# A change to a kernel

A Trainium2 kernel in Tile. Each change is traced through the code before it is run; then its result is given, and at the end why.

## The inputs

From the reference program:

~~~python
D_MODEL = 1024
BATCH = 1
SEQ = 1024
DEPTH = 1
ATTN_WIDTH = D_MODEL // 2
ATTN_HEAD_DIM = 64
ATTN_QK_DIM = ATTN_HEAD_DIM // 2
ATTN_HEADS = ATTN_WIDTH // ATTN_HEAD_DIM
POOL_WIDTH = D_MODEL // 4
POOL_WINDOWS = (2, 4, 8, 16)
POOL_GROUPS = len(POOL_WINDOWS)
POOL_GROUP_DIM = POOL_WIDTH // POOL_GROUPS
CONV_WIDTH = D_MODEL // 4
CONV_GROUPS = 4
CONV_K = 3
MIX_WIDTH = ATTN_WIDTH + POOL_WIDTH + CONV_WIDTH
IN_WIDTH = 3 * ATTN_WIDTH + POOL_WIDTH + 3 * CONV_WIDTH
D_FF = ((8 * D_MODEL // 3 + 255) // 256) * 256
Q_BLOCK = 128
EPS = 1e-6
kernel_name = "hymba_style_diffattn_pool_shortconv_encoder"
_drawn_inputs = setup_inputs
def setup_inputs(seed: int = 0) -> dict:
    key = jax.random.key(seed)
    ks = jax.random.split(key, 20)
    f32 = jnp.float32
    n = lambda k, shape, s: jax.random.normal(k, shape, f32) * s
    return {
        "x": n(ks[0], (BATCH, SEQ, D_MODEL), 1.0),
        "c": n(ks[1], (BATCH, D_MODEL), 1.0),
        "w_ada": n(ks[2], (DEPTH, D_MODEL, 6 * D_MODEL), D_MODEL ** -0.5),
        "b_ada": n(ks[3], (DEPTH, 6 * D_MODEL), 0.02),
        "g_mix": 1.0 + n(ks[4], (DEPTH, D_MODEL), 0.1),
        "w_in": n(ks[5], (DEPTH, D_MODEL, IN_WIDTH), D_MODEL ** -0.5),
        "lambda_q1": n(ks[6], (DEPTH, ATTN_QK_DIM), 0.1),
        "lambda_k1": n(ks[7], (DEPTH, ATTN_QK_DIM), 0.1),
        "lambda_q2": n(ks[8], (DEPTH, ATTN_QK_DIM), 0.1),
        "lambda_k2": n(ks[9], (DEPTH, ATTN_QK_DIM), 0.1),
        "g_subln": 1.0 + n(ks[10], (DEPTH, ATTN_WIDTH), 0.1),
        "w_pool": n(ks[11], (DEPTH, POOL_GROUPS, POOL_GROUP_DIM, POOL_GROUP_DIM), POOL_GROUP_DIM ** -0.5),
        "pool_scale": 1.0 + n(ks[12], (DEPTH, POOL_WIDTH), 0.1),
        "conv_w": n(ks[13], (DEPTH, CONV_K, CONV_WIDTH), 0.5),
        "w_out": n(ks[14], (DEPTH, MIX_WIDTH, D_MODEL), MIX_WIDTH ** -0.5),
        "g_ffn": 1.0 + n(ks[15], (DEPTH, D_MODEL), 0.1),
        "w_gate_up": n(ks[16], (DEPTH, D_MODEL, 2 * D_FF), D_MODEL ** -0.5),
        "w_down": n(ks[17], (DEPTH, D_FF, D_MODEL), D_FF ** -0.5),
        "g_final": 1.0 + n(ks[18], (D_MODEL,), 0.1),
    }
def setup_inputs(seed=0):
    import zlib
    import numpy as np
    out = dict(_drawn_inputs(seed))
    spreads = {}
    factors = {'lambda_q1': 8.0, 'lambda_k1': 8.0, 'lambda_q2': 6.15, 'lambda_k2': 8.0}
    for name, (base, spread) in spreads.items():
        noise = np.random.default_rng([zlib.crc32(name.encode()), seed]).standard_normal(out[name].shape)
        drawn = base * np.exp(spread * noise) if base else spread * noise
        out[name] = __import__('jax').numpy.asarray(drawn.astype(out[name].dtype))
    for name, factor in factors.items():
        out[name] = (out[name] * factor).astype(out[name].dtype)
    return out
~~~

## The kernel

This version passes the check below. Parts that the changes do not touch are left out, as marked.

~~~python
from collections import deque
from contextlib import ExitStack
import concourse.bass as bass
import concourse.tile as tile
from concourse import mybir
from concourse._compat import with_exitstack
F32 = mybir.dt.float32
F32R = mybir.dt.float32r
I32 = mybir.dt.int32
BF16 = mybir.dt.bfloat16
AF = mybir.ActivationFunctionType
ALU = mybir.AluOpType
AX = mybir.AxisListType
PSUM = bass.MemoryType.PSUM
DRAM = bass.MemoryType.DRAM
P = 128
S = 1024
D = 1024
NK = D // P
NH = 8
DQ = 32
DV = 64
DFF = 2816
NF = DFF // P
EPS = 1e-6
LAMBDA_INIT = 0.8 - 0.6
QSCALE = DQ ** -0.5
# ... lines 28 to 34 stand in the diff
    ctx: ExitStack,
    tc: tile.TileContext,
    x, w_ada1, w_ada2, b_ada, w_in, w_pool, w_out, w_gate_up, w_down, g_final,
    vecs, lams4, k_tab, k_diag, k_kb, k_qb,
    out,
):
    nc = tc.nc
    x = x[0]
    out = out[0]
    w_out, w_down, w_pool = w_out[0], w_down[0], w_pool[0]
    f = lambda ap: ap.bitcast(F32)
    const = ctx.enter_context(tc.tile_pool(name="const", bufs=1))
    dram = ctx.enter_context(tc.tile_pool(name="dram", bufs=1, space=DRAM))
    wst = ctx.enter_context(tc.tile_pool(name="wst", bufs=2))
    small = ctx.enter_context(tc.tile_pool(name="small", bufs=4))
    qk_dram = {(a, j): dram.tile([2, P, S], F32R, name=f"{a}_dram{j}") for a in "qk" for j in range(4)}
    x1_dram = dram.tile([8, P, D], F32, name="x1_dram")
    gt_dram = dram.tile([2, D], F32, name="gt_dram")
    t_dram = dram.tile([3, P, 4, S // 2], F32, name="t_dram")
    a_dram = dram.tile([7, NF // 2, P, S // 2], F32, name="a_dram")
    y_dram = dram.tile([NK, P, S], F32, name="y_dram")
    est = ExitStack()
    early = est.enter_context(tc.tile_pool(name="early", bufs=1))
    ist = ExitStack()
    init = ist.enter_context(tc.tile_pool(name="init", bufs=1))
# ... lines 60 to 74 left out
    amul = const.tile([P, 2, NK], F32, name="amul")
    gs8 = early.tile([P, 4], F32, name="gs8")
    neglam = early.tile([P, 1], F32, name="neglam")
    psM = ctx.enter_context(tc.tile_pool(name="psM", bufs=2, space=PSUM))
    psS = est.enter_context(tc.tile_pool(name="psS", bufs=2, space=PSUM))
    psT = est.enter_context(tc.tile_pool(name="psT", bufs=2, space=PSUM))
    hst = ExitStack()
    hpool = hst.enter_context(tc.tile_pool(name="hpool", bufs=1, side="right"))
    hh = [hpool.tile([P, S], F32R, tag=f"hh{k}", name=f"hh{k}") for k in range(NK)]
    hl = [hpool.tile([P, S], F32R, tag=f"hl{k}", name=f"hl{k}") for k in range(NK)]
    def inv_sqrt(dst, v, eng):
        n = v.shape[1]
        i = small.tile([P, 8], I32, tag="ni", name="ni")[:, :n]
        t = small.tile([P, 8], F32, tag="nt", name="nt")[:, :n]
        nc.vector.tensor_scalar(i, v.bitcast(I32), 1, None, op0=ALU.arith_shift_right)
        nc.vector.tensor_scalar(dst.bitcast(I32), i, -1.0, float(0x5F3759DF), op0=ALU.mult, op1=ALU.add)
        for _ in range(3):
            eng.tensor_tensor(t, dst, dst, op=ALU.mult)
            if eng is nc.vector:
                eng.scalar_tensor_tensor(t, t, -0.5, v, op0=ALU.mult, op1=ALU.mult)
                eng.scalar_tensor_tensor(dst, t, 1.5, dst, op0=ALU.add, op1=ALU.mult)
                continue
            eng.tensor_tensor(t, t, v, op=ALU.mult)
            eng.tensor_scalar(t, t, -0.5, 1.5, op0=ALU.mult, op1=ALU.add)
            eng.tensor_tensor(dst, dst, t, op=ALU.mult)
    RS = float(2 ** 26)
    def inv_rms(dst, s, b):
        w = small.tile([P, 4], F32, tag="nw", name="nw")
        v, nv, h = w[:, 0:1], w[:, 1:2], w[:, 2:3]
        i = w[:, 3:4].bitcast(I32)
        ts = nc.vector.tensor_scalar
        ts(v, s, RS / D, b, op0=ALU.mult, op1=ALU.add)
        ts(i, v.bitcast(I32), 1, None, op0=ALU.arith_shift_right)
        ts(dst.bitcast(I32), i, -1.0, float(0x5F3759DF), op0=ALU.mult, op1=ALU.add)
        ts(nv, v, -1.0, None, op0=ALU.mult)
        for c in (3.0, 12.0, 768.0):
            ts(h, dst, dst, nv, op0=ALU.mult, op1=ALU.mult)
            ts(dst, h, c, dst, op0=ALU.add, op1=ALU.mult)
    def gemv_rows(pt, wt, j0, nj):
        for j in range(j0, j0 + nj):
            q = 32 * (j % 4)
            nc.tensor.matmul(pt[q:q + 32, :], cz[:, j, :], wt[:, j - j0, :],
                             start=(j < 4), stop=(j >= 4), tile_position=(0, q))
    def row_cols(pc, rows):
        for i in range(4):
            nc.tensor.transpose(pc[:, i * P:(i + 1) * P], rows[:, i * P:(i + 1) * P], ident)
        cols = small.tile([P, 4], F32, tag="cols", name="cols")
# ... lines 122 to 127 left out
    def prep(src, hi_eng, lo_eng, pool=wst, bufs=2):
        raw = pool.tile([P, NK, P], F32, tag="raw", name="raw", bufs=bufs)
        nc.sync.dma_start(raw, src)
        hi = pool.tile([P, NK, P], F32R, tag="hi", name="whi", bufs=bufs)
        lo = pool.tile([P, NK, P], F32R, tag="lo", name="wlo", bufs=bufs)
        for a, b in ((0, 4), (4, 8)):
            if hi_eng is nc.scalar:
                nc.scalar.copy(hi[:, a:b], raw[:, a:b])
            else:
                hi_eng.tensor_copy(hi[:, a:b], raw[:, a:b])
            lo_eng.tensor_tensor(lo[:, a:b], raw[:, a:b], f(hi[:, a:b]), op=ALU.subtract)
        return hi, lo
    pq = psS.tile([P, S], F32, tag="S", name="pq")
    pk = psS.tile([P, S], F32, tag="S", name="pk")
    with ExitStack() as st:
        sx = st.enter_context(tc.tile_pool(name="sx", bufs=1))
        sw = st.enter_context(tc.tile_pool(name="sw", bufs=2))
        xt, wad = [], {}
        def load_x(u):
            for t in range(4 * u, 4 * u + 4, 2):
                a = sw.tile([P, 2, D], F32, tag="wada", name="x2", bufs=9)
                for i in range(2):
                    nc.sync.dma_start(a[:, i], x[(t + i) * P:(t + i + 1) * P, :])
                    xt.append(a[:, i])
# ... lines 152 to 159 left out
        w0.append(prep(w_in[4], nc.scalar, nc.vector))
# ... lines 161 to 168 left out
        xT = sx.tile([P, NK, S], F32, name="xT")
        sqd = sx.tile([P, S], F32, name="sqd")
        def x_root(t0, n):
            sl = slice(t0, t0 + n)
            for t in range(t0, t0 + n):
                nc.scalar.activation(sqd, xt[t], AF.Square, accum_out=ss[:, t:t + 1])
            nc.vector.tensor_scalar(rs[:, sl], ss[:, sl], 1.0 / D, EPS, op0=ALU.mult, op1=ALU.add)
            inv_sqrt(rs2[:, sl], rs[:, sl], nc.vector)
        def x_tile(t):
            nc.vector.tensor_scalar(xt[t], xt[t], rs2[:, t:t + 1], None, op0=ALU.mult)
            for g, (pool, tag) in enumerate(((psM, "mm"), (psT, "pt"))):
                pt = pool.tile([P, 512], F32, tag=tag, name="ptx")
                for k in range(4):
                    nc.tensor.transpose(pt[:, k * P:(k + 1) * P], xt[t][:, (4 * g + k) * P:(4 * g + k + 1) * P], ident)
                dst = xT[:, 4 * g:4 * g + 4, t * P:(t + 1) * P]
                src = pt.rearrange("p (k n) -> p k n", n=P)
                if g == 0:
                    nc.scalar.copy(dst, src)
# ... lines 187 to 190 left out
            pgs[q] = pt = psT.tile([P, 512], F32, tag="pt", name="pg")
# ... lines 192 to 199 left out
            cols = row_cols(psT.tile([P, 512], F32, tag="pt", name="pc"), rows)
# ... lines 201 to 247 left out
    sst = ExitStack()
    sp_ = sst.enter_context(tc.tile_pool(name="sp", bufs=1, side="right"))
    def proj_steps(w, done):
        hi, lo = w
        pp = []
        for half in range(2):
            pp.append(psM.tile([P, 512], F32, tag="mm", name=f"pp{half}"))
# ... lines 255 to 264 left out
        th = sp_.tile([P, S], F32R, tag="pU", name="qkh", bufs=1)
# ... lines 266 to 285 left out
    def vdone(pair):
        def fn(pp):
# ... lines 288 to 290 left out
            def late():
                vn = ap.tile([P, NK, P], F32, tag="vn", name="vn", bufs=2)
                for u in range(2):
                    pt = psM.tile([P, 512], F32, tag="mm", name="ptv")
# ... lines 295 to 301 left out
    def ystore(idx, ap_, lo=0, n=S):
        nc.sync.dma_start(y_dram[idx, :, lo:lo + n], ap_)
    def pooldone(ci):
        def fn(pp):
            W = 1040
            U = sp_.tile([P, W], F32, tag="pU", name="pU", bufs=1)
            A = sp_.tile([P, W], F32, tag="pA", name="pA", bufs=1)
            B = sp_.tile([P, W], F32, tag="pB", name="pB", bufs=1)
# ... lines 310 to 331 left out
            def late():
                for u in range(2):
                    pt = psM.tile([P, 512], F32, tag="mm", name="ptp")
                    nc.tensor.matmul(pt, wp, U[:, 8 + u * 512:8 + (u + 1) * 512], start=True, stop=True)
                    ys = ap.tile([P, 512], F32, tag="ysf", name="ys", bufs=1)
# ... lines 337 to 339 left out
            return late
        return fn
    cv = {}
    def conv_c(ci):
        def fn(pp):
            cs = sp_.tile([P, S], F32, tag="pA", name="cs", bufs=1)
            for u in range(2):
                nc.scalar.copy(cs[:, u * 512:(u + 1) * 512], pp[u])
            cv["c"] = cs
        return fn
    def conv_x(ci):
        def fn(pp):
            U = sp_.tile([P, 1026], F32, tag="pU", name="cU", bufs=1)
            nc.gpsimd.memset(U[:, 0:1], 0.0)
            nc.gpsimd.memset(U[:, 1025:1026], 0.0)
            for u in range(2):
                nc.vector.tensor_tensor(U[:, 1 + u * 512:1 + (u + 1) * 512], pp[u],
                                        cv["c"][:, u * 512:(u + 1) * 512], op=ALU.mult)
            t = sp_.tile([P, S], F32, tag="pB", name="ct", bufs=1)
            w = lambda i: vcol[:, 70 + 2 * i + ci:71 + 2 * i + ci]
            nc.scalar.activation(t, U[:, 0:1024], AF.Copy, scale=w(0))
            nc.vector.scalar_tensor_tensor(t, U[:, 1:1025], w(1), t, op0=ALU.mult, op1=ALU.add)
            nc.vector.scalar_tensor_tensor(t, U[:, 2:1026], w(2), t, op0=ALU.mult, op1=ALU.add)
            cv["t"] = t
        return fn
    def conv_b(ci):
        def fn(pp):
            for u in range(2):
                ys = ap.tile([P, 512], F32, tag="ysf", name="ysc", bufs=1)
                nc.vector.tensor_tensor(ys, pp[u], cv["t"][:, u * 512:(u + 1) * 512], op=ALU.mult)
                ystore(6 + ci, ys, u * 512, 512)
        return fn
    ada_rows = {}
    def ada_steps(n, u, wt):
        pt = psM.tile([P, 512], F32, tag="mm", name="pga")
        for j in range(4):
            q = 32 * j
            nc.tensor.matmul(pt[q:q + 32, :], cz[:, 4 * u + j, :], wt[:, j, :],
                             start=True, stop=True, tile_position=(0, q))
        yield GEMV_US
        if u == 0:
            ada_rows[n] = sp_.tile([P, 512], F32, tag="rows", name="rows2", bufs=1)
            nc.scalar.copy(ada_rows[n], pt)
            return None
        rows = ada_rows[n]
        nc.vector.tensor_tensor(rows, rows, pt, op=ALU.add)
        def late():
            if 6 <= n < 10:
                mod_cols(rows, n, psM, "mm")
            else:
                pb = psM.tile([P, 512], F32, tag="mm", name="pb")
                nc.tensor.matmul(pb[0:1, :], ones, rows, start=True, stop=True)
                r1 = ap.tile([P, 512], F32, tag="ysf", name="row1", bufs=1)
                nc.scalar.copy(r1[0:1, :], pb[0:1, :])
                nc.sync.dma_start(gt_dram[n // 6:n // 6 + 1, (n % 2) * 512:(n % 2) * 512 + 512], r1[0:1, :])
        return late
    def ada_load(n, u):
        wt = sp_.tile([P, 4, 512], F32, tag="wad", name="wada2", bufs=1)
        nc.sync.dma_start(wt, w_ada2[n - 4, u])
        return wt
    yn, ctxs = {}, {}
    def qk(u, p):
        h, qb = u // 8, u % 8
        if qb % 4 == 0 and p == 0:
            ctxs[u // 4] = {"zt": small.tile([P, 2, 4], F32, tag="zt", name="zt"), "dt": []}
        zt = ctxs[u // 4]["zt"]
        slot = qb % 4
        Q, K = stacks[("q", h)], stacks[("k", h)]
        qs = slice(qb * P, (qb + 1) * P)
        sp = psS.tile([P, S], F32, tag="S", name="sp")
# ... lines 410 to 414 left out
        nm = small.tile([P, 1], F32, tag="nm", name="nm")
        nc.vector.tensor_reduce(nm, sp, axis=AX.X, op=ALU.max, negate=True)
        e = ap.tile([P, S], F32, tag="E", name="E", bufs=5)
        nc.scalar.activation(e, sp, AF.Exp, bias=nm, accum_out=zt[:, p, slot:slot + 1])
        ctxs[u // 4].setdefault(slot, []).append(e)
    def combine_e(u):
        cx = ctxs[u // 4]
        slot = u % 4
        zt, E = cx["zt"], cx[slot]
        r = small.tile([P, 1], F32, tag="r", name="r")
        nc.vector.reciprocal(r, zt[:, 1, slot:slot + 1])
        nr = small.tile([P, 1], F32, tag="nr", name="nr")
        nc.vector.scalar_tensor_tensor(nr, zt[:, 0, slot:slot + 1], neglam, r, op0=ALU.mult, op1=ALU.mult)
        nc.vector.scalar_tensor_tensor(E[0], E[1], nr, E[0], op0=ALU.mult, op1=ALU.add)
    def transpose_e(u, g):
        cx = ctxs[u // 4]
        slot = u % 4
        E = cx[slot]
        if slot % 2 == 0 and g == 0:
            cx["dt"].append(ap.tile([P, NK, 256], F32, tag="dt", name="dt", bufs=2))
        dt = cx["dt"][-1]
        pt = psT.tile([P, 512], F32, tag="pt", name="ptd")
        for t in range(4):
            kc = 4 * g + t
            nc.tensor.transpose(pt[:, t * P:(t + 1) * P], E[0][:, kc * P:(kc + 1) * P], ident)
        nc.scalar.copy(dt[:, 4 * g:4 * g + 4, (slot % 2) * P:(slot % 2 + 1) * P],
                       pt.rearrange("p (a b) -> p a b", b=P))
    def tail_av(w):
        h = w // 2
        cx = ctxs[w]
        vn = vnat[h // 2]
        c0 = (h % 2) * DV
        po = psT.tile([P, 512], F32, tag="pt", name="po")
        for kc in range(NK):
            for sub in range(2):
                nc.tensor.matmul(po[sub * 64:sub * 64 + 64, :256], vn[:, kc, c0:c0 + DV],
                                 cx["dt"][sub][:, kc, :], start=(kc == 0), stop=(kc == NK - 1),
                                 tile_position=(0, sub * 64))
        oT = ap.tile([P, 256], F32, tag="oT", name="oT", bufs=2)
        nc.scalar.copy(oT, po[:, :256])
        cx["oT"] = oT
    def tail_norm(w):
# ... lines 457 to 459 left out
        pn = psT.tile([P, 512], F32, tag="pt", name="pn")
# ... lines 461 to 463 left out
        nc.scalar.copy(o4.rearrange("p (s j) d -> p s j d", s=2),
# ... lines 465 to 467 left out
        ms = small.tile([P, 4], F32, tag="ms", name="ms")
        nc.vector.tensor_reduce(ms, sq, axis=AX.X, op=ALU.add)
        z2 = small.tile([P, 4], F32, tag="z2", name="z2")
        nc.vector.scalar_tensor_tensor(z2, zt[:, 0, :], EPS, zt[:, 0, :], op0=ALU.mult, op1=ALU.mult)
        vv = small.tile([P, 4], F32, tag="vv", name="vv")
        nc.vector.scalar_tensor_tensor(vv, ms, 1.0 / DV, z2, op0=ALU.mult, op1=ALU.add)
        rr = small.tile([P, 4], F32, tag="rr", name="rr")
        inv_sqrt(rr, vv, nc.vector)
        key = (h // 2, w % 2)
        if key not in yn:
            yn[key] = ap.tile([P, 4, P], F32, tag="yn", name="yn", bufs=2)
        c0 = (h % 2) * DV
        nc.vector.tensor_tensor(yn[key][:, :, c0:c0 + DV], o4,
                                rr.unsqueeze(2).to_broadcast([P, 4, DV]), op=ALU.mult)
    def tail_y(w):
        h = w // 2
        if h % 2 == 0:
            return
        pair, win = h // 2, w % 2
        yt = yn[(pair, win)]
        py = psT.tile([P, 512], F32, tag="pt", name="py")
        for b in range(4):
            nc.tensor.transpose(py[:, b * P:(b + 1) * P], yt[:, b, :], ident)
        ys = ap.tile([P, 512], F32, tag="ysa", name="ysa", bufs=1)
        nc.scalar.activation(ys, py, AF.Copy, scale=gs8[:, pair:pair + 1])
        ystore(pair, ys, win * 512, 512)
    def job(fc, done):
        def load():
            with tc.high_priority(PRIO_LOAD):
                return prep(w_in[fc], nc.scalar, nc.vector)
        def fin(pp):
            with tc.high_priority(PRIO_DONE):
                return done(pp)
        return load, (lambda w: proj_steps(w, fin))
    def ada_job(n, u):
        return (lambda: ada_load(n, u)), (lambda w: ada_steps(n, u, w))
    def gate_bc(r, gt):
        n = 2 + 3 * r
        m = wst.tile([P, D], F32, tag="lo", name="m_bc")
        nc.sync.dma_start(gt, b_ada[0:1, n * D:(n + 1) * D].to_broadcast([P, D]))
        nc.sync.dma_start(m, gt_dram[r:r + 1, :].to_broadcast([P, D]))
        nc.vector.tensor_tensor(gt, gt, m, op=ALU.add)
        return gt
    jobs = [job(8, vdone(0))]
    for j in range(1, 4):
        jobs.append(job(j, lambda pp, j=j: spill(j, "q", pp, QSCALE)))
        jobs.append(job(4 + j, lambda pp, j=j: spill(j, "k", pp, 1.0)))
        if j < 3:
            jobs.append(job(11 + j, pooldone(j - 1)))
        jobs.append(job(8 + j, vdone(j)))
    for ci in range(2):
        jobs.append(job(16 + ci, conv_c(ci)))
        jobs.append(job(18 + ci, conv_x(ci)))
        jobs.append(job(14 + ci, conv_b(ci)))
    n_proj = len(jobs)
# ... lines 523 to 537 stand in the diff
        if state["next"] is None and jobs:
            load, gen = jobs.popleft()
            state["next"] = gen(load())
    def step():
        if state["cur"] is None:
            feed()
            state["cur"], state["next"] = state["next"], None
            if state["cur"] is None:
                if state["late"]:
                    state["late"].popleft()[1]()
                    return True
                return False
            feed()
        try:
            prog[0] += next(state["cur"])
            for x in list(state["late"]):
                x[0] -= 1
                if x[0] == 0:
                    state["late"].remove(x)
                    x[1]()
        except StopIteration as e:
            state["cur"] = None
# ... lines 560 to 596 stand in the diff
    load_stack(0, "k")
    NU = NH * 8
    for _ in range(PRE_STEPS):
        step()
    base = prog[0]
    def pump(c):
        goal = base + (fill_us - base) * c / FILL_END
        while prog[0] < goal and step():
# ... lines 605 to 611 stand in the diff
        if live:
            h = u // 8
            if u % 8 == 0 and h + 1 < NH:
                while ("k", (h + 1) // 2) not in spilled:
                    step()
                load_stack(h + 1, "q")
                load_stack(h + 1, "k")
            with tc.high_priority(PRIO_SCORE):
                qk(u, 0)
        with tc.high_priority(PRIO_SCORE):
            if 0 <= b < NU:
                combine_e(b)
        pump(u + 0.25)
        with tc.high_priority(PRIO_TAIL):
            if b % 4 == 0 and b >= 4 and b // 4 <= 2 * NH:
                tail_av(b // 4 - 1)
                prog[0] += AV_US
        if live:
            pump(u + 0.5)
# ... lines 631 to 641 stand in the diff
        with tc.high_priority(PRIO_TAIL):
            if b % 4 == 1 and b >= 5:
# ... lines 644 to 665 stand in the diff
    fst = ExitStack()
    fp = fst.enter_context(tc.tile_pool(name="fp", bufs=1))
    psB = ctx.enter_context(tc.tile_pool(name="psB", bufs=1, space=PSUM))
    bm = {n: [fp.tile([P, 4, H], F32R, name=f"{n}{x}") for x in "hl"] for n in ("b11", "b21", "b22", "t1")}
    def split(hi, lo, raw, eng=nc.vector):
        nc.scalar.copy(hi, raw)
        return eng.tensor_tensor(lo, raw, f(hi), op=ALU.subtract)
    def bank():
        return psB.tile([P, H], F32, tag="g", name="g", bufs=6)
    wt, bk = {}, {}
    def w_raw(fi, up):
        raw = (gq if up else wst).tile([P, NK, P], F32, tag="raw", name="raw", bufs=1 if up else 2)
        nc.sync.dma_start(raw, w_gate_up[NF * up + fi])
        return raw
    def w_pair(pool, th, tl, raw, n=NK, bufs=2):
        hi = pool.tile([P, n, P], F32R, tag=th, name=th, bufs=bufs)
        lo = pool.tile([P, n, P], F32R, tag=tl, name=tl, bufs=bufs)
        split(hi, lo, raw)
        return hi, lo
    def w_first(fi):
        g = w_raw(fi, 0)
        wt[fi] = {"g": g, "a1": w_pair(wst, "hi", "lo", g)}
    def w_up(fi):
        wt[fi]["u"] = w_raw(fi, 1)
    def w_s12(fi):
        w = wt[fi]
        g, u = w["g"], w["u"]
        a = gr.tile([P, NK, P], F32, tag="sr", name="s12", bufs=2)
        nc.gpsimd.tensor_tensor(a[:, 0:4], u[:, 0:4], u[:, 4:8], op=ALU.add)
        nc.vector.tensor_tensor(a[:, 4:8], a[:, 0:4], g[:, 0:4], op=ALU.subtract)
        w["s2"] = a[:, 4:8]
        w["s12"] = w_pair(gr, "h2", "l2", a)
    def w_s34(fi):
        w = wt[fi]
        g, u = w["g"], w["u"]
        b = gr.tile([P, NK, P], F32, tag="sr", name="s34", bufs=2)
        nc.gpsimd.tensor_tensor(b[:, 0:4], g[:, 0:4], u[:, 0:4], op=ALU.subtract)
        nc.vector.tensor_tensor(b[:, 4:8], g[:, 4:8], w["s2"], op=ALU.subtract)
        w["s34"] = w_pair(gq, "h3", "l3", b, bufs=1)
    def w_a22(fi):
        w, u = wt[fi], wt[fi]["u"]
        w["a22"] = w_pair(gp, "h4", "l4", u[:, 4:8], 4, 1)
    def prod(ps, w, k0, b, first, last, cs=slice(0, H)):
        hi, lo = w
        bh, bl = bm[b]
        for k in range(4):
            for i, (x, y) in enumerate(((hi, bh), (lo, bh), (hi, bl))):
                nc.tensor.matmul(ps[:, cs], x[:, k0 + k, :], y[:, k, cs],
                                 start=(first and k == 0 and i == 0), stop=(last and k == 3 and i == 2))
    def full(w, k0, b):
        ps = bank()
        prod(ps, w, k0, b, True, True)
        return ps
    with ExitStack() as st:
        op = st.enter_context(tc.tile_pool(name="op", bufs=1))
# ... lines 721 to 754 stand in the diff
                    nc.scalar.activation(ht[:, k, :], pt[:, b * P:(b + 1) * P], AF.Identity,
                                         scale=amul[:, 1, k:k + 1], bias=modc[:, 24 + k:25 + k])
            hts[t] = ht
            if t < 4:
                cs = slice(t * P, (t + 1) * P)
                for n, raw in (("b11", ht[:, 0:4]), ("b21", ht[:, 4:8])):
                    split(bm[n][0][:, :, cs], bm[n][1][:, :, cs], raw)
            else:
                combine(t - 4)
        def combine(j):
# ... lines 765 to 796 stand in the diff
        gq = gst.enter_context(tc.tile_pool(name="gq", bufs=1, side="right"))
        gt2 = gr.tile([P, D], F32, name="gt2")
        w_up(0)
# ... lines 800 to 821 stand in the diff
    gp = fst.enter_context(tc.tile_pool(name="gp", bufs=1))
    ev = {}
    def tmp(n):
        return gp.tile([P, H], F32, tag=n, name=n)
    def add(d, a, b, op=ALU.add):
        nc.vector.tensor_tensor(d, a, b, op=op)
    def add_p(d, a, b, op=ALU.add):
        nc.gpsimd.tensor_tensor(d, a, b, op=op)
    def s1(fi, ps=None):
        w = wt[fi]
        e = ev[fi] = {n: tmp(n) for n in ("t0", "c11", "x", "p5")}
        ps = ps or (full(w["a1"], 0, "b11"), full(w["a1"], 4, "b21"))
        nc.scalar.copy(e["t0"], ps[0])
        add(e["c11"], e["t0"], ps[1])
        nc.scalar.activation(e["c11"], e["c11"], AF.Silu)
    def s2(fi):
        w, e = wt[fi], ev[fi]
        act = gp.tile([P, S], F32, tag="act", name="act", bufs=2)
        c12, c22 = act[:, :H], act[:, H:]
        nc.scalar.copy(e["p5"], full(w["s12"], 0, "t1"))
        add(e["x"], e["t0"], full(w["s12"], 4, "t2"))
        add(c12, e["x"], full(w["s34"], 4, "b22"))
        add_p(c12, c12, e["p5"])
        nc.scalar.activation(c12, c12, AF.Silu)
        add(e["x"], e["x"], full(w["s34"], 0, "t3"))
        add_p(c22, e["x"], e["p5"])
        add_p(c22, c22, c12, ALU.mult)
        add(e["x"], e["x"], full(w["a22"], 0, "t4"))
        add(c12, e["c11"], e["x"], ALU.mult)
        m = fi // 2
        if fi % 2 == 0:
# ... lines 853 to 855 left out
        a11, a21 = ev["a"][:, :H], ev["a"][:, H:]
        nc.sync.dma_start(a_dram[1, m], c12)
        nc.sync.dma_start(a_dram[2, m], c22)
        ss = gp.tile([P, 3, H], F32, tag="ss", name="ss")
        add_p(ss[:, 0], a21, c22)
        add_p(ss[:, 1], ss[:, 0], a11, ALU.subtract)
        add_p(ss[:, 2], c12, ss[:, 1], ALU.subtract)
        add_p(a21, a11, a21, ALU.subtract)
# ... lines 864 to 866 left out
    for fi in range(NF):
        s1(fi, bk.get(fi))
        s2(fi)
        if fi == 0:
            w_up(1)
            w_s12(1)
            w_s34(1)
            w_a22(1)
        if fi + 2 < NF:
            w_first(fi + 2)
            w_up(fi + 2)
            w_s12(fi + 2)
            w_s34(fi + 2)
            w_a22(fi + 2)
    gate_bc(1, gt2)
    gst.close()
    NM = NF // 2
    wd = w_down.rearrange("(m two p) n -> two p m n", two=2, p=P)
    B, late = {}, deque()
    def a_in(i, m, n):
        if i:
            raw = B["rq"].tile([P, 2, H], F32, tag="araw", name="araw", bufs=3)[:, :n]
        else:
            raw = gr.tile([P, 2, H], F32, tag="sr", name="araw", bufs=2)[:, :n]
        B["in"] = nc.sync.dma_start(raw, a_dram[i, m:m + n].rearrange("m p n -> p m n"))
        return raw
    def pair(pool, th, tl, raw, n):
        if n < 2:
            hi, lo = (B["rq"].tile([P, 1, H], F32R, tag="1" + t, name="s" + t) for t in (th, tl))
        else:
            hi, lo = (pool.tile([P, 2, H], F32R, tag=t, name="s" + t, bufs=2) for t in (th, tl))
        B["lo"] = split(hi, lo, raw)
        return hi, lo
    def b_load(dst, i, j, m, n):
        nc.sync.dma_start(dst, wd[i, :, m:m + n, j * H:(j + 1) * H])
    def down_mm(acc, t, i, a, b, first, last):
        (ah, al), (dh, dl) = a, b
        ts_ = slice(t * P, (t + 1) * P)
        for c, (x, y) in enumerate(((ah, dh), (al, dh), (ah, dl))):
            nc.tensor.matmul(acc, x[:, i, ts_], y[:, i], start=first and c == 0, stop=last and c == 2)
    ms = [(m, min(2, NM - m)) for m in range(0, NM, 2)]
    def down(ai, get, acc, done=None, nt=0):
        held = []
        for m, n in ms:
            a = a_in(ai, m, n)
            b = get(m, n)
            ops = pair(gr, "h2", "l2", a, n), pair(wst, "hi", "lo", b, n)
            left = (NM - m + 1) // 2
            for _ in range(-(-len(late) // left)):
                late.popleft()()
            if m + 2 * nt >= NM:
                held.append((m, n, ops))
# ... lines 919 to 928 left out
    def banks(lo):
        if lo:
            return [psM.tile([P, H], F32, tag="mm", name="acc") for _ in range(2)] + [bank(), bank()]
        return [bank() for _ in range(4)]
    def open_blocks():
        fst.close()
        rp = ctx.enter_context(tc.tile_pool(name="rp", bufs=1))
        rq = B["rq"] = ctx.enter_context(tc.tile_pool(name="rq", bufs=1, side="right"))
        for n in ("11", "21"):
            B[n] = rp.tile([P, NM, H], F32, name="b" + n)
        rp = ctx.enter_context(tc.tile_pool(name="rp2", bufs=1))
        B["22"] = rp.tile([P, NM, H], F32, name="b22")
        B["12"] = rq.tile([P, NM, H], F32, name="b12")
        B["ca"] = rp.tile([P, 4, D], F32, name="ca")
        B["u"] = rq.tile([P, 4, H], F32, name="u")
        B["g"] = rp.tile([P, D], F32, name="gfin")
        B["sq"] = rq.tile([P, H], F32, name="sq")
# ... lines 946 to 952 left out
    def get_t2(m, n):
        with tc.issue_after(B["lo"].ins):
            add(blk("22", m, n), blk("22", m, n), blk("12", m, n), ALU.subtract)
            add(blk("11", m, n), blk("22", m, n), blk("11", m, n), ALU.subtract)
        return blk("22", m, n)
    def get_t1(m, n):
        with tc.issue_after(B["lo"].ins):
            add(blk("21", m, n), blk("22", m, n), blk("21", m, n), ALU.subtract)
# ... lines 961 to 965 left out
    def pre_12(m, n):
# ... lines 967 to 969 left out
        add(blk("12", m, n), blk("12", m, n), blk("11", m, n), ALU.subtract)
# ... lines 971 to 977 left out
    def get_11(m, n):
        if m == 2:
            open_blocks()
        if m < 2:
            raw = wst.tile([P, 2, H], F32, tag="raw", name="rawd")[:, :n]
        else:
            raw = blk("11", m, n)
# ... lines 985 to 995 left out
    ca, us, ssq = B["ca"], B["u"], B["ssq"]
# ... lines 997 to 1125 left out
        for ci in range(2):
# ... lines 1127 to 1134 left out
def kernel(**inputs):
# ... lines 1136 to 1142 left out
    for name, a in _arrays(inputs).items():
        arrays[f"in_{name}_dram"] = a
        args.append(nc.dram_tensor(f"in_{name}_dram", a.shape, _mybir.dt.from_np(a.dtype), kind="ExternalInput").ap())
    for i, (shape, dtype) in enumerate(_OUTS):
        dt = _mybir.dt.from_np(_np.dtype(dtype))
        args.append(nc.dram_tensor(f"out_{i}_dram", shape, dt, kind="ExternalOutput").ap())
# ... lines 1149 to 1152 left out
~~~

## The check

Each version is built for the chip and then run in the instruction-level simulator with its race detector on. The run must end, and the outputs must be finite and agree with the reference within bounds. A version can fail by a data race, a semaphore race, a deadlock, NaN or inf, wrong values, a read of memory that it has not written, or a refusal by the build. The simulator fills memory that was never written with NaN and refuses most reads of bytes that still belong to an earlier tile. Tile gives a tile its slot at its first write; tiles of one tag take their slots in the order in which the code first writes them, while other ready work may be reordered; a deadlock over slots is found when the kernel is built.

## Change 1, to the kernel above

~~~diff
--- before.py
+++ after.py
@@ -28,7 +28,7 @@
 WINDOWS = (2, 4, 8, 16)
 NB = 24
 PRIO_START, PRIO_SCORE, PRIO_TAIL, PRIO_LOAD, PRIO_DONE = 50, 70, 75, 0, 0
-PRE_STEPS, FILL_END, OUT_AT = 14, 59, 63
+PRE_STEPS, FILL_END = 14, 66
 MM_US, AV_US, GEMV_US = 0.232, 3.8, 1.3
 @with_exitstack
 def kernel_body(
@@ -523,15 +523,101 @@
     halves = [ada_job(n, u) for n in range(4, 12) for u in range(2)]
     first = n_proj - len(halves)
     jobs = deque(y for i, x in enumerate(jobs) for y in ([x] if i < first else [x, halves[i - first]]))
-    woh, wol = [], []
-    def wo_load(k):
-        raw = wst.tile([P, D], F32, tag=("raw", "hi", "lo")[k % 3], name="wor")
+    woh, wol, wor = {}, {}, {}
+    K_EARLY, K_LATE = (4, 5, 6, 7, 0, 1, 2), 3
+    gates = {}
+    def wo_raw(k):
+        raw = wor[k] = wst.tile([P, D], F32, tag=("raw", "hi", "lo", "raw")[len(wor) % 4], name="wor")
         nc.sync.dma_start(raw, w_out[k * P:(k + 1) * P, :])
-        woh.append(hpool.tile([P, D], F32R, tag=f"hh{k}", name=f"woh{k}"))
-        wol.append(hpool.tile([P, D], F32R, tag=f"hl{k}", name=f"wol{k}"))
-        nc.scalar.copy(woh[k], raw)
-        nc.vector.tensor_tensor(wol[k], raw, f(woh[k]), op=ALU.subtract)
-    fill_us = n_proj * 48 * MM_US + len(halves) * GEMV_US + 15 * AV_US
+        nc.vector.tensor_tensor(raw, raw, gates[0], op=ALU.mult)
+    def wo_split(k):
+        if k not in wor:
+            wo_raw(k)
+        woh[k] = hpool.tile([P, D], F32R, tag=f"hh{k}", name=f"woh{k}")
+        wol[k] = hpool.tile([P, D], F32R, tag=f"hl{k}", name=f"wol{k}")
+        nc.scalar.copy(woh[k], wor[k])
+        nc.vector.tensor_tensor(wol[k], wor[k], f(woh[k]), op=ALU.subtract)
+    po_ = {}
+    def switch_load():
+        gates[0] = gate_bc(0, sp_.tile([P, 1040], F32, tag="pU", name="gt1", bufs=1)[:, :D])
+        for k in K_EARLY[:3]:
+            wo_raw(k)
+    def switch_steps(_):
+        while state["late"]:
+            state["late"].popleft()[1]()
+        for k in K_EARLY + (K_LATE,):
+            wo_split(k)
+        sst.close()
+        po_["A"] = hst.enter_context(tc.tile_pool(name="opA", bufs=1, side="right"))
+        po_["x"] = [po_["A"].tile([P, 512], F32, tag="xt", name="xt", bufs=3)]
+        y_load(0)
+        yield 0.0
+    yops = {}
+    def y_load(t):
+        if t in yops or t > 7:
+            return
+        pool, ts_ = po_["A"], slice(t * P, (t + 1) * P)
+        yr = pool.tile([P, 7, P], F32, tag="yr", name="yr")
+        nc.sync.dma_start(yr[:, 0:4], y_dram[4:8, :, ts_].rearrange("k p n -> p k n"))
+        nc.sync.dma_start(yr[:, 4:7], y_dram[0:3, :, ts_].rearrange("k p n -> p k n"))
+        yh = pool.tile([P, 7, P], F32R, tag="yh", name="yh", bufs=2)
+        yl = pool.tile([P, 7, P], F32R, tag="yl", name="yl", bufs=2)
+        nc.scalar.copy(yh, yr)
+        nc.vector.tensor_tensor(yl, yr, f(yh), op=ALU.subtract)
+        yops[t] = yh, yl
+    def out_early(t):
+        def gen(_):
+            y_load(t)
+            yh, yl = yops[t]
+            for u in range(2):
+                us = slice(u * 512, (u + 1) * 512)
+                xt = po_["x"].pop() if po_["x"] else po_["A"].tile([P, 512], F32, tag="xt", name="xt", bufs=3)
+                nc.sync.dma_start(xt, x[t * P:(t + 1) * P, us])
+                po = psM.tile([P, 512], F32, tag="mm", name="po")
+                for j, k in enumerate(K_EARLY):
+                    for i, (a, b) in enumerate(((yh, woh), (yl, woh), (yh, wol))):
+                        nc.tensor.matmul(po, a[:, j, :], b[k][:, us], start=(j == 0 and i == 0),
+                                         stop=(j == 6 and i == 2))
+                    if j in (1, 3, 5):
+                        if u == 0 and j == 3:
+                            y_load(t + 1)
+                        yield 6 * MM_US
+                nc.vector.tensor_tensor(xt, xt, po, op=ALU.add)
+                nc.sync.dma_start(x1_dram[t, :, us], xt)
+                yield 3 * MM_US
+        return (lambda: None), gen
+    jobs.append((switch_load, switch_steps))
+    jobs.extend(out_early(t) for t in range(8))
+    x1t = {}
+    def x1_rows(g, tiles):
+        pool, cs = po_["A"], slice(g * 512, (g + 1) * 512)
+        yr = pool.tile([P, 4, P], F32, tag="yr", name="yr")
+        nc.sync.dma_start(yr, y_dram[K_LATE, :, cs].rearrange("p (t n) -> p t n", n=P))
+        yh = pool.tile([P, 4, P], F32R, tag="yh", name="yh", bufs=2)
+        yl = pool.tile([P, 4, P], F32R, tag="yl", name="yl", bufs=2)
+        nc.scalar.copy(yh, yr)
+        nc.vector.tensor_tensor(yl, yr, f(yh), op=ALU.subtract)
+        for t, xt in zip(range(4 * g, 4 * g + 4), tiles):
+            x1t[t] = xt
+            nc.sync.dma_start(xt, x1_dram[t])
+            for u in range(2):
+                us = slice(u * 512, (u + 1) * 512)
+                po = psM.tile([P, 512], F32, tag="mm", name="po")
+                for i, (a, b) in enumerate(((yh, woh), (yl, woh), (yh, wol))):
+                    nc.tensor.matmul(po, a[:, t % 4, :], b[K_LATE][:, us], start=(i == 0), stop=(i == 2))
+                nc.vector.tensor_tensor(xt[:, us], xt[:, us], po, op=ALU.add)
+            nc.sync.dma_start(x1_dram[t], xt)
+    def norm_rows(ts_, junk):
+        n = len(ts_)
+        s2 = small.tile([P, 4], F32, tag="s2", name="s2")
+        for i, t in enumerate(ts_):
+            nc.scalar.activation(junk(), x1t[t], AF.Square, accum_out=s2[:, i:i + 1])
+        r2 = small.tile([P, 4], F32, tag="r2", name="r2")
+        nc.vector.tensor_scalar(s2[:, :n], s2[:, :n], 1.0 / D, EPS, op0=ALU.mult, op1=ALU.add)
+        inv_sqrt(r2[:, :n], s2[:, :n], nc.vector)
+        for i, t in enumerate(ts_):
+            nc.vector.tensor_scalar(x1t[t], x1t[t], r2[:, i:i + 1], None, op0=ALU.mult)
+    fill_us = n_proj * 48 * MM_US + len(halves) * GEMV_US + 15 * AV_US + 8 * 42 * MM_US
     state = {"cur": None, "next": None, "late": deque()}
     prog = [0.0]
     def feed():
@@ -560,37 +646,6 @@
             if e.value:
                 state["late"].append([getattr(e.value, "at", 3), e.value])
         return True
-    x1t = {}
-    def out_steps(t, pool, bufs, xpool=None):
-        ts_ = slice(t * P, (t + 1) * P)
-        yr = pool.tile([P, NK, P], F32, tag="yr", name="yr", bufs=1)
-        nc.sync.dma_start(yr, y_dram[:, :, ts_].rearrange("k p n -> p k n"))
-        ys = []
-        for a in (0, 4):
-            yh = pool.tile([P, 4, P], F32R, tag=f"yh{a}", name="yh", bufs=bufs)
-            yl = pool.tile([P, 4, P], F32R, tag=f"yl{a}", name="yl", bufs=bufs)
-            nc.scalar.copy(yh, yr[:, a:a + 4])
-            nc.vector.tensor_tensor(yl, yr[:, a:a + 4], f(yh), op=ALU.subtract)
-            ys.append((yh, yl))
-        xt = xpool.tile([P, D], F32, name="xe") if xpool else opA.tile([P, D], F32, tag="xt", name="xt", bufs=2)
-        nc.sync.dma_start(xt, x[ts_, :])
-        for u in range(2):
-            us = slice(u * 512, (u + 1) * 512)
-            po = psM.tile([P, 512], F32, tag="mm", name="po")
-            for k in range(NK):
-                yh, yl = ys[k // 4]
-                for i, (a, b) in enumerate(((yh, woh), (yl, woh), (yh, wol))):
-                    nc.tensor.matmul(po, a[:, k % 4, :], b[k][:, us], start=(k == 0 and i == 0),
-                                     stop=(k == NK - 1 and i == 2))
-            nc.vector.tensor_tensor(po, po, gt1[:, us], op=ALU.mult)
-            nc.vector.tensor_tensor(xt[:, us], xt[:, us], po, op=ALU.add)
-            if not u:
-                yield
-        nc.sync.dma_start(x1_dram[t], xt)
-        x1t[t] = xt
-    def out_proj(*a):
-        for _ in out_steps(*a):
-            pass
     spill(0, "q", (pq[:, :512], pq[:, 512:]), QSCALE)
     spill(0, "k", (pk[:, :512], pk[:, 512:]), 1.0)
     load_stack(0, "q")
@@ -605,7 +660,6 @@
             pass
     order_pe = ExitStack()
     order_pe.enter_context(tc.manual_schedule(engines={mybir.EngineType.PE}))
-    outs = []
     for u in range(NU + 5):
         b = u - 1
         live = u < NU
@@ -631,11 +685,6 @@
             with tc.high_priority(PRIO_SCORE):
                 qk(u, 1)
             pump(u + 0.75)
-        if not jobs and state["cur"] is None and live and not woh:
-            while state["late"]:
-                step()
-            for k in range(NK):
-                wo_load(k)
         with tc.high_priority(PRIO_SCORE):
             if 0 <= b < NU:
                 transpose_e(b, 0)
@@ -644,22 +693,15 @@
                 tail_norm(b // 4 - 1)
             if b % 4 == 3 and b >= 7:
                 tail_y(b // 4 - 1)
-        if outs:
-            next(outs[0], None)
         pump(u + 1)
         with tc.high_priority(PRIO_SCORE):
             if 0 <= b < NU:
                 transpose_e(b, 1)
-        if u == OUT_AT:
+        if u == NU + 3:
             while step():
                 pass
-            sst.close()
-            opA = hst.enter_context(tc.tile_pool(name="opA", bufs=1, side="right"))
-            gt1 = gate_bc(0, opA.tile([P, D], F32, tag="gt1", name="gt1"))
-            outs = [out_steps(0, opA, 1), out_steps(1, opA, 1)]
-        elif outs and u % 2 == 1:
-            for _ in outs.pop(0):
-                pass
+            x1_rows(0, [wst.tile([P, D], F32, tag=g, name="x1") for g in ("raw", "hi", "lo", "raw")])
+            norm_rows(range(4), lambda: ap.tile([P, S], F32, tag="E", name="junk", bufs=5))
     order_pe.close()
     est.close()
     H = S // 2
@@ -721,34 +763,18 @@
         for k in range(NK):
             nc.vector.scalar_tensor_tensor(amul[:, 1, k:k + 1], modc[:, 32 + k:33 + k], 1.0,
                                            vcol[:, 56 + k:57 + k], op0=ALU.add, op1=ALU.mult)
-        xhat, hts = {}, {}
-        def norm2(t):
-            xt = x1t[t]
-            s2 = small.tile([P, 2], F32, tag="s2", name="s2")
-            if t == 7:
-                xh = xt
-                for u in range(2):
-                    us = slice(u * H, (u + 1) * H)
-                    nc.scalar.activation(bank(), xt[:, us], AF.Square, accum_out=s2[:, u:u + 1])
-                nc.vector.tensor_tensor(s2[:, 0:1], s2[:, 0:1], s2[:, 1:2], op=ALU.add)
-            else:
-                xh = op.tile([P, D], F32, tag="xh", name="xh", bufs=1)
-                nc.scalar.activation(xh, xt, AF.Square, accum_out=s2[:, 0:1])
-            r2 = small.tile([P, 1], F32, tag="r2", name="r2")
-            inv_rms(r2, s2[:, 0:1], RS * EPS)
-            nc.vector.tensor_scalar(xh, xt, r2, None, op0=ALU.mult)
-            xhat[t] = xh
+        hts = {}
         def transpose2(t):
-            xh = xhat[t]
-            ht = op.tile([P, NK, P], F32, tag="ht", name="ht", bufs=3)
+            xh = x1t[t]
+            ht = op.tile([P, NK, P], F32, tag="ht", name="ht", bufs=5)
             for u in range(2):
-                pt = psM.tile([P, H], F32, tag="mm", name="pth") if t == 7 else bank()
+                pt = psM.tile([P, H], F32, tag="mm", name="pth")
                 for b in range(4):
                     k = 4 * u + b
                     nc.tensor.transpose(pt[:, b * P:(b + 1) * P], xh[:, k * P:(k + 1) * P], ident)
                 for b in range(4):
                     k = 4 * u + b
-                    if u and t in (3, 7):
+                    if u and t < 4:
                         nc.vector.tensor_scalar(ht[:, k, :], pt[:, b * P:(b + 1) * P], amul[:, 1, k:k + 1],
                                                 modc[:, 24 + k:25 + k], op0=ALU.mult, op1=ALU.add)
                         continue
@@ -765,32 +791,29 @@
             cs = slice(j * P, (j + 1) * P)
             ha, hb = hts[j], hts[j + 4]
             b11, b21, b12, b22 = ha[:, 0:4], ha[:, 4:8], hb[:, 0:4], hb[:, 4:8]
-            t1, t2, t3, t4 = (op.tile([P, 4, P], F32, tag=f"t{i}", name=f"t{i}", bufs=1) for i in range(1, 5))
-            ge = nc.vector if j == 3 else nc.gpsimd
-            ge.tensor_tensor(t1, b12, b11, op=ALU.subtract)
-            for n, raw in (("t1", t1), ("b22", b22)):
+            ge = nc.gpsimd if j < 3 else nc.vector
+            nc.vector.tensor_tensor(b11, b12, b11, op=ALU.subtract)
+            for n, raw in (("t1", b11), ("b22", b22)):
                 split(bm[n][0][:, :, cs], bm[n][1][:, :, cs], raw)
-            nc.vector.tensor_tensor(t2, b22, t1, op=ALU.subtract)
-            nc.gpsimd.tensor_tensor(t3, b22, b12, op=ALU.subtract)
-            nc.gpsimd.tensor_tensor(t4, b21, t2, op=ALU.subtract)
-            for i, raw in enumerate((t2, t3, t4)):
+            ge.tensor_tensor(b12, b22, b12, op=ALU.subtract)
+            nc.vector.tensor_tensor(b22, b22, b11, op=ALU.subtract)
+            ge.tensor_tensor(b21, b21, b22, op=ALU.subtract)
+            for i, raw in enumerate((b22, b12, b21)):
                 if j < 3:
                     nc.sync.dma_start(t_dram[i, :, :, cs], raw)
                 else:
                     n = f"t{i + 2}"
                     split(bm[n][0][:, :, cs], bm[n][1][:, :, cs], raw)
-        order = (0, 1, 4, 5, 2, 6, 3, 7)
-        norm2(order[0])
-        for i in range(2, 7):
-            out_proj(order[i], opA, 1)
-            transpose2(order[i - 2])
-            norm2(order[i - 1])
+        x1_rows(1, [hpool.tile([P, D], F32, tag=f"hh{k}", name="x1") for k in (4, 5)] +
+                [op.tile([P, D], F32, tag="x1", name="x1", bufs=2) for _ in range(2)])
+        for t in range(4):
+            transpose2(t)
         for fi in range(2):
             w_first(fi)
-        transpose2(order[5])
-        out_proj(order[7], opA, 1, op)
-        norm2(order[6])
-        norm2(order[7])
+            bk[fi] = full(wt[fi]["a1"], 0, "b11"), full(wt[fi]["a1"], 4, "b21")
+        norm_rows((4, 5, 6, 7), lambda: hpool.tile([P, D], F32, tag="hh6", name="junk"))
+        for t in (4, 5, 6):
+            transpose2(t)
         hst.close()
         gr = ctx.enter_context(tc.tile_pool(name="gr", bufs=1, side="right"))
         gst = ExitStack()
@@ -800,22 +823,13 @@
         part = slice(0, 3 * P)
         for n in ("t2", "t3", "t4"):
             bm[n] = [gq.tile([P, 4, H], F32R, name=f"{n}{x}") for x in "hl"]
+        w_s12(0)
+        transpose2(7)
+        for n in ("t2", "t3", "t4"):
             nc.sync.dma_start(f(bm[n][1][:, :, part]), t_dram[int(n[1]) - 2, :, :, part])
         def t_split(n):
             split(bm[n][0][:, :, part], bm[n][1][:, :, part], f(bm[n][1][:, :, part]))
-        def first_half(a):
-            cs = slice(a * H // 2, (a + 1) * H // 2)
-            for fi in range(2):
-                if not a:
-                    bk[fi] = bank(), bank()
-                for i, n in enumerate(("b11", "b21")):
-                    prod(bk[fi][i], wt[fi]["a1"], 4 * i, n, not a, bool(a), cs)
-        first_half(0)
-        transpose2(order[6])
-        w_s12(0)
         t_split("t2")
-        transpose2(order[7])
-        first_half(1)
         t_split("t3")
         t_split("t4")
         w_s34(0)
~~~

### Trace

1. Hunks in order.
 - Constants: `FILL_END` goes 59 to 66, and `OUT_AT` goes.
 - `wo_load` becomes `wo_raw`/`wo_split` with gated weights (wst raw/hi/lo, hpool `hh`/`hl`).
 - New jobs `switch_load`/`switch_steps` (pU gate, `sst.close()`, pool opA) and eight `out_early` jobs (psM `mm`, `xt`, `yr`, `yh`, `yl`).
 - New `x1_rows` and `norm_rows`. `fill_us` grows by 8·42·MM_US.
 - `out_steps`, the `wo_load` trigger and the OUT_AT block go. `x1_rows(0)` runs at u = NU+3.
 - FFN start: `norm2` and `inv_rms` use go, `ht` gets 5 buffers, `combine` works in place, `full` replaces `first_half`, `w_s12(0)` and `transpose2(7)` move.

2. Gate algebra. `raw * gates[0]` scales column n of w_out by gate n, the same as scaling output column n. `gate_bc(0, ...)` reads `gt_dram` row 0, written by the lates of n = 4 and 5. The switch job is loaded while the last half (n = 11, u = 1) is current, so those lates have run. The pU tile holds 1040 elements and its view has 1024. The operation is legal on VectorE.

3. wst slots. `wor` lengths 0..7 give raw, hi, lo, raw, raw, hi, lo, raw for k = 4,5,6,7,0,1,2,3. Does the third raw tile (k=0) wait for something later? It needs k=4 released, and `wo_split(4)` comes earlier in the code. For k=3 the third-last raw is k=7, split already. No cycle.

4. Pool stack. `switch_steps` drains the lates, which use `rows` in sp_, then splits all eight, then closes sst. The gate's last reader is `wo_raw(3)`, before the close. The new opA needs 3·2048 + 3584 + 2·3584 + 2·3584 = 24064 bytes. The removed opA held 4096 + 8192 + 4096 + 8192 = 24576 bytes in the same place with est still open, so it fits.

5. Index order of y. `yr[:, 0:4]` takes y_dram 4..7 and `yr[:, 4:7]` takes 0..2, matching K_EARLY (4,5,6,7,0,1,2). The group closes at j = 6, i = 2, and two psM slots serve it with no lates left.

6. Who writes y_dram[0:3] before `y_load(0)`? Row 2, columns 0..511 comes from `ystore(pair, ys, win * 512, 512)` with pair 2, win 0, so h = 5 and w = 10. `tail_y(b // 4 - 1)` runs for b % 4 == 3, so w = 10 needs b = 47, u = 48. In that trip it stands after pump(48.25), pump(48.5) and pump(48.75), and before pump(49). Nothing in `switch_steps` tests for it, whereas the removed code read y only from u = 64 on, at first with window 0 columns.

7. When is the switch traced? n_proj = 1 + 4 + 4 + 3 + 6 = 18. Projection work is 18·48·0.232 = 200.45, and the 16 halves add 20.8, giving 221.25. `tail_av` adds 3.8 at u = 5, 9, ..., 45, which is 11 times by u = 48, or 41.8. So `prog` stands at 263.05 when the last half is done. `fill_us` = 221.25 + 57 + 77.95 = 356.2.

8. The goal is base + (356.2 − base)·c/66. At c = 48.75 it is 263.1 + 0.26·base, already above 263.05 for any base ≥ 0. The base follows 14 steps. The yields inside `proj_steps` are left out; if they sum to 48·MM_US per job, as `fill_us` counts, the base is roughly 10 to 33. With base 10, c = 48.5 gives 10 + 346.2·0.7348 = 264.4, above 263.05. With base 20, c = 47.75 gives 20 + 336.2·0.7235 = 263.2, so the switch falls at the end of trip 47. A `StopIteration` step adds nothing, so the loop goes straight on to `next` of the switch generator.

9. In that call `y_load(0)` traces `nc.sync.dma_start(yr[:, 4:7], y_dram[0:3, :, ts_]...)`. The store of row 2, window 0 is traced later, in trip 48. Tile orders accesses by the code, so the load goes first and the store waits behind it. Row 2, columns 0..127 was never written. `yh`, `yl` and x1 rows 0..127 would be made from those bytes. A yield total smaller than 48·MM_US would only bring the switch earlier; a somewhat larger total could move it past pump(48.75), and that is the one unseen escape.

10. Could forced steps change this? `while ("k", (h + 1) // 2) not in spilled` only advances the jobs, never delays them.

11. Later windows. Columns 512.. of row 2 need w = 11, b = 51, u = 52, and `y_load(4)` comes a little over three early jobs after the switch. At 9.74 each against 5.1 per trip, less AV, that is around u = 55. This one is in time.

12. Row 3. `x1_rows(0)` at u = 67 follows `tail_y(14)` at u = 64. `x1_rows(1)` follows the loop, whose last trip u = 68 (b = 67) holds `tail_y(15)`.

13. FFN part. In place, `b12 = b22 - b12` precedes `b22 = b22 - b11`, and the split of b22 precedes both, so t1..t4 keep their values. `full` for fi 0 and 1 holds 4 of 6 banks after b11 and b21 are complete. Op space: ht 20480 + x1 8192 = 28672 bytes, against the old 4096 + 12288 + 8192 + 4096 = 28672. x1 of t = 4, 5 in hpool is transposed before `hst.close()`, and x1 of 7 lies in op.

14. Weighing. The build has no visible obstacle, and slots and space close. The fault met first is the premature load of y_dram row 2, fixed by trace order and so the same on every schedule. The forecast is a read of never-written DRAM. The remaining doubt is the unprinted yield costs.

Verdict before the run: it reads memory that it has not written, or goes out of bounds (chance of passing: 14 in 100).

### Result

The version deadlocked.

~~~text
DeadlockException: Deadlock detected!
Tile stq_3170 (needed by I-3171, InstDMACopy from kernel.py::279) is waiting for a slot of tag 'stq' (without tag= or offset=, a tile's tag is its name) of pool 'ap' (bufs=2); all of that tag's slots are held by stq_1946, stq_2585.
Tile stk_3175 (needed by I-3176, InstDMACopy from kernel.py::279) is waiting for a slot of tag 'stk' (without tag= or offset=, a tile's tag is its name) of pool 'ap' (bufs=2); all of that tag's slots are held by stk_1951, stk_2590.
Tile cU_4074 (needed by I-4075, InstMemset from kernel.py::353) is waiting for a slot of tag 'pU' of pool 'sp' (bufs=1); all of that tag's slots are held by cU_3433.
Tile whi_3444 (needed by I-3446, InstTensorCopy from kernel.py::135) is waiting for a slot of tag 'hi' of pool 'wst' (bufs=2); all of that tag's slots are held by whi_3009, whi_3205.
Tile raw_3853 (needed by I-3854, InstDMACopy from kernel.py::130) is waiting for a slot of tag 'raw' (without tag= or offset=, a tile's tag is its name) of pool 'wst' (bufs=2); all of that tag's slots are held by raw_3442, raw_3686.
Tile wada2_3226 (needed by I-3227, InstDMACopy from kernel.py::398) is waiting for a slot of tag 'wad' of pool 'sp' (bufs=1); all of that tag's slots are held by wada2_3021.
Tile ptv_3051 (needed by I-3052, InstMatmult from kernel.py::297) is waiting for a slot of tag 'mm' of pool 'psM' (bufs=2); all of that tag's slots are held by pp0_3023, ptv_3045.
Tile vn_3044 (needed by I-3050, InstTensorCopy from kernel.py::298) is waiting for a slot of tag 'vn' (without tag= or offset=, a tile's tag is its name) of pool 'ap' (bufs=2); all of that tag's slots are held by vn_1439, vn_2358.
If the tiles on a line above must be live at the same time, raise bufs= for their tag or give some of them another tag.
  line 1163, in kernel: with _tile.TileContext(nc) as tc:
~~~

## Trying a fix

`vn_3044` needs a slot held by `vn_1439` and `vn_2358`; by the job order these are likely pairs 3, 1 and 2. Pair 1 is last read by `tail_av(7)`, traced in trip 33. `ptv_3045` waits for `vn`, `ptv_3051` for `mm`, and under `manual_schedule` nothing later on PE can run. The longer `fill_us` over `FILL_END` 66 raised the slope from about 4.4 to 5.1 a trip (base near 18, likely). `vdone(3)`'s late falls due at 149.4 plus seven `AV_US`, 176: trip 31, against 36 before. The same pace traces `y_load(0)` before `tail_y(10)` of trip 48. A repair can keep the projections at their former pace and pay for the `out_early` jobs after trip 48; more `vn` buffers would leave that early load.

~~~diff
--- before.py
+++ after.py
@@ -29,5 +29,5 @@
 NB = 24
 PRIO_START, PRIO_SCORE, PRIO_TAIL, PRIO_LOAD, PRIO_DONE = 50, 70, 75, 0, 0
-PRE_STEPS, FILL_END = 14, 66
+PRE_STEPS, FILL_END, EARLY_AT, EARLY_END = 14, 59, 49, 66
 MM_US, AV_US, GEMV_US = 0.232, 3.8, 1.3
 @with_exitstack
@@ -618,5 +618,6 @@
         for i, t in enumerate(ts_):
             nc.vector.tensor_scalar(x1t[t], x1t[t], r2[:, i:i + 1], None, op0=ALU.mult)
-    fill_us = n_proj * 48 * MM_US + len(halves) * GEMV_US + 15 * AV_US + 8 * 42 * MM_US
+    fill_us = n_proj * 48 * MM_US + len(halves) * GEMV_US + 15 * AV_US
+    early_us = 8 * 42 * MM_US
     state = {"cur": None, "next": None, "late": deque()}
     prog = [0.0]
@@ -657,4 +658,5 @@
     def pump(c):
         goal = base + (fill_us - base) * c / FILL_END
+        goal += early_us * max(0.0, c - EARLY_AT) / (EARLY_END - EARLY_AT)
         while prog[0] < goal and step():
             pass
~~~

Up to c = 49 the goals equal those of the passing kernel, so pair 3's `vn` again follows `tail_av(7)`. Twelve `AV_US` plus 221.25 is 266.9, while the goal at 49 is about 234; the switch falls near trip 53, after `tail_y(10)` and `tail_y(11)`. The early jobs end near 63 to 64. Slots and pool bytes are unchanged. The remaining risk is a fault in the switch or the FFN start that the deadlock hid. Chance of passing: 76 in 100.

The patched version passed the check.

The run confirms that the old slope to c = 49 plus an early term clears the deadlock and passes; neither line was tested alone, nor the version on a chip. It cures by pacing and gives up the earlier switch; `y_load` still has no test for stored rows. With base 18, `pump(52.75)` has goal 267.9 against 266.9, so "after `tail_y(10)` and `tail_y(11)`" fails for `tail_y(11)`, though `y_load(4)` comes later. On the same count the early jobs end at `pump(62.75)`, in trip 62 and not near 63 to 64, and in the deadlocked version the late of `vdone(3)` falls due at `pump(30.75)`, in trip 30 and not 31. Base 18 and 149.4 guess at left-out yields.

## Why change 1 failed

The rule is that, under the fixed PE order, filler work on PE that cannot get its `psM` slot until a copy into `vn` is done must stand after the last PE reader of the tile whose `vn` slot that copy needs. It comes from `bufs=2`, `manual_schedule` and the job list.

That the pair is the last one follows from tag order: a conv tile already holds `pU`, and the `qkh` tiles of the last two spills, likely traced before it, need projections from PE. PE therefore stood past them, in `vdone(3)`'s late. The `stq`, `stk`, `cU`, `hi`, `raw` and `wad` lines likely follow from the same stop.

Before the change only the pace protected these lines: at 278.25 over 59 trips the late fell after trip 33. No code tested for it.

The rule for the y rows is that a load from `y_dram` must be traced after the store of the same bytes, since Tile orders accesses by the code. The removed code had that from `OUT_AT`; the patched version has it from pacing again.

On a chip. The build stops while the instructions are being ordered, so no program exists and nothing reaches a chip.

The trace in hindsight. Step 8 worked out the new goal line but used it only to place the switch. No step asked what else the steeper line brings forward. Step 3 tested slot cycles for `wst` alone, and step 14 then said "slots and space close" without visiting `vn = ap.tile([P, NK, P], F32, tag="vn", name="vn", bufs=2)`. Missing was a comparison of each `vdone` late with the `tail_av` that frees its slot, for the last pair `tail_av(7)` at u = 33. The printed lines show that risk; the exact trip depends on unprinted yields.

Step 10 is right that forced steps cannot delay the switch. Step 14 is false where it sees no visible obstacle in the build and calls the load of y_dram row 2 the fault met first: the deadlock stops the build before any load can run.

The early `y_load(0)` is sound by the arithmetic of steps 7 to 9, given their assumed yields, but no run showed it. The patched version moves the switch past trip 48, so its pass neither proves nor refutes that fault. The byte sums of steps 4 and 13 recount correctly.

To carry over. When a change alters the pace of filler work traced into a fixed engine order, compare each filler tile's first write with the last reader of the tile whose slot it takes, for every tag with few buffers.
